# A change to a kernel

A Trainium2 kernel in raw Bass. Each change is traced through the code before it is run; then its result is given, and at the end why.

## The inputs

From the reference program:

~~~python
D_MODEL = 1024
BATCH = 1
SEQ = 256
DEPTH = 2
A_HEADS = 4
A_DK = 64
A_DV = 64
B_HEADS = 8
B_GROUPS = 2
B_HPG = B_HEADS // B_GROUPS
B_DH = 64
C_HEADS = 4
C_DH = 64
MIX_WIDTH = A_HEADS * A_DV + B_HEADS * B_DH + C_HEADS * C_DH
D_FF = 4 * D_MODEL
ROPE_THETA = 500000.0
ROT_DIM = B_DH // 4
EPS = 1e-6
NEG_BIG = -1e30
POS_BIG = 1e30
TINY = 1e-30
HGRN_CHUNK = 64
CMP_BLOCK = 32
CMP_STRIDE = 16
CMP_HIDDEN = 128
SEL_BLOCK = 64
SEL_TOPK = 16
WINDOW = 512
NSA_QBLOCK = 64
FOX_QBLOCK = 128
IN_SPLIT = (
    A_HEADS * A_DK, A_HEADS * A_DK, A_HEADS * A_DV, A_HEADS * A_DV,
    B_HEADS * B_DH,
    B_GROUPS * B_DH, B_GROUPS * B_DH,
    B_GROUPS * B_DH, B_GROUPS * B_DH,
    B_GROUPS * B_DH, B_GROUPS * B_DH,
    3 * B_HEADS,
    C_HEADS * C_DH, C_HEADS * C_DH, C_HEADS * C_DH, C_HEADS,
)
IN_WIDTH = sum(IN_SPLIT)
CTX_LEN = 256
GRID_W = 64
HALF = 0.5
D_FF_2 = 2816
N_ADA = 9
CONV_CH = 384
CONV_K = 31
N_HEADS = 8
Q_LORA = 384
KV_LORA = 256
QK_NOPE = 64
def setup_inputs(seed=0):
    out = dict(first_inputs(seed))
    for name, value in second_inputs(seed + 1).items():
        if name != "x":
            out[name + "_2"] = value
    return out
def setup_inputs(seed=0):
    import zlib
    import numpy as np
    out = dict(_drawn_inputs(seed))
    spreads = {}
    factors = {'norm1_g': 2.701,
     'hgrn_lb_logits': 4.128,
     'hgrn_onorm_g': 7.458,
     'nsa_qn_g': 8.0,
     'nsa_kn_g': 8.0,
     'nsa_cmp_pos': 8.0,
     'fox_qn_g': 8.0,
     'fox_kn_g': 8.0,
     'fox_fb': 54.104,
     'ctx_2': 8.0,
     'c_ctx_2': 3.484,
     'b_ada_2': 5.036,
     'g_ffn1_2': 8.0,
     'g_mix_2': 8.0,
     'b_dw_2': 63.257,
     'ln_g_conv_2': 64.0,
     'ln_b_conv_2': 64.0,
     'b_pw_conv_2': 50.68,
     'g_qnorm_2': 8.0,
     'w_uq_2': 4.855,
     'g_kvnorm_2': 8.0,
     'b_fourier_2': 57.067,
     'b_bgate_2': 41.358,
     'g_ffn2_2': 8.0,
     'g_final_2': 7.745}
    for name, (base, spread) in spreads.items():
        noise = np.random.default_rng([zlib.crc32(name.encode()), seed]).standard_normal(out[name].shape)
        drawn = base * np.exp(spread * noise) if base else spread * noise
        out[name] = jnp.asarray(drawn.astype(out[name].dtype))
    for name, factor in factors.items():
        out[name] = (out[name] * factor).astype(out[name].dtype)
    return out
~~~

## The kernel

This version passes the check below. Parts that the changes do not touch are left out, as marked.

~~~python
from contextlib import ExitStack
import numpy as np
import concourse.bass as bass
from concourse import mybir
F32 = mybir.dt.float32
U32 = mybir.dt.uint32
F32R = mybir.dt.float32r
ALU = mybir.AluOpType
ACT = mybir.ActivationFunctionType
AX_X = mybir.AxisListType.X
P = 128
D = 1024
KT = D // P
T = 256
TT = T // P
DEPTH = 2
EPS = 1e-6
NEG_BIG = -1e30
TINY = 1e-30
DH = 64
LN_SPLIT = 2.0 ** 60
LOG_EXP = "natural_log_exp_and_others"
N_CMP = 15
CMP_L = 32
HG_CHUNK = 64
HG_LEVELS = (32, 16, 8, 4, 2, 1)
FF1 = 4 * D // P
FF2 = 22
CONV_K = 31
PAD = CONV_K // 2
TP = T + 2 * PAD
CT = 3
QH = 8
NOPE = 64
ROPE = 32
QK = NOPE + ROPE
ATTN_SCALE = float(QK) ** -0.5
G4 = 4
COL_GROUP = 32
COL_GROUPS = 4
class Product:
    def __init__(self, chunk, group, n, tiles, split, split0):
        self.chunk, self.group, self.n, self.tiles, self.cpg = chunk, group, n, tiles, len(tiles)
        self.split, self.split0 = split, split0
class Segment:
    def __init__(self, pattern, chunk, times, at):
        self.pattern, self.chunk, self.times, self.at = pattern, chunk, times, at
class Group:
    def __init__(self, m, at, i, per):
        self.m, self.at, self.i, self.per = m, at, i, per
class Unit:
    def __init__(self, kind, tt, h=0, g=0, j=0, first=False, last=False):
        self.kind, self.tt, self.h, self.g, self.j = kind, tt, h, g, j
        self.first, self.last = first, last
SLOTS = 4
SLOT_TILES = 8
def stream_plan():
    plan, chunk, group, split0 = {}, 0, 0, 0
    order = []
    for l in range(DEPTH):
        order += [("in_t", l, 18, (8,), (0,)), ("in_a", l, 7, (8,), ()), ("cmp", l, 2, (8,) * 4, ()),
                  ("ada", l, 72, (8,), ()), ("wo", l, 8, (8,), (0,)),
                  ("up", l, FF1, (8,), (0,)), ("down", l, 8, (8,) * 4, (0, 1, 2, 3))]
    for l in range(DEPTH):
        order += [("ffn1", l, FF2, (8, 8), (0, 1)), ("ffn1_out", l, 8, (8, 8, 6), (1,)),
                  ("conv_in", l, CT, (8, 8), (0, 1)), ("lat_in", l, 10, (8,), (0,)),
                  ("uq", l, QH, (3,), ()), ("uk", l, QH, (2,), ()), ("uv", l, 1, (8,), ()),
                  ("mrg_conv", l, 8, (3, 8), (1,)), ("mrg_four", l, 8, (4, 8), (1,)), ("mrg_mla", l, 8, (4, 8), (1,)),
                  ("mix_out", l, 8, (8,), ()), ("ffn2", l, FF2, (8, 8), (0, 1)),
                  ("ffn2_out", l, 8, (8, 8, 6), (1,))]
    for name, l, n, tiles, split in order:
        plan[name, l] = Product(chunk, group, n, tiles, split, split0)
        chunk += n * len(tiles)
        split0 += n * len(split)
        if name not in ("ada", "uv"):
            group += n
    return plan
PLAN = stream_plan()
def period(chunks):
    return next(n for n in range(2, 2 * SLOTS + 1, 2) if n * chunks % SLOTS == 0)
def segments():
    out, seen, pos = [], {}, 0
    for lin in PLAN.values():
        pattern = lin.tiles if len(set(lin.tiles)) > 1 else lin.tiles[:1]
        times = lin.n * lin.cpg // len(pattern)
        if out and out[-1].pattern == pattern:
            out[-1].times += times
        else:
            out.append(Segment(pattern, pos, times, dict(seen)))
        for w in pattern:
            seen[w] = seen.get(w, 0) + times
        pos += times * len(pattern)
    return out, seen
SEGMENTS, WIDTHS = segments()
CONST_ALL = [("ident", P), ("ones_d", P), ("fold", 2)]
CONST_1 = [("blk64", P), ("rot", P), ("dup", 2 * P), ("rotdup", 2 * P), ("cos", T), ("sin", T),
           ("ccos", 2 * N_CMP), ("csin", 2 * N_CMP), ("causal", P), ("cmask", TT * N_CMP),
           ("cneg", TT * N_CMP), ("own", QH), ("tri", TT * T), ("gtk", TT * T), ("reset", 2 * T), ("lvl", 8 * P)]
CONST_2 = [("ones_ct", P), ("ones_kv", P), ("rot96", P), ("dft_c", 2 * P), ("dft_t", TT * 2 * T), ("mcos", T),
           ("msin", T)]
def columns(items):
    at, out = 0, {}
    for name, n in items:
        out[name] = (at, n)
        at += n
    return out, at
CONST_SETS = [columns(c) for c in (CONST_ALL, CONST_1, CONST_2)]
# ... lines 108 to 111 left out
PARAM_ALL = [("lb", 4), ("cvec", 16), ("gfin", 8), ("bada", 72 * DEPTH)]
PARAM_SETS = [columns(PARAM_ALL), columns([(f"{n}@{l}", c) for l in range(DEPTH) for n, c in PARAM_L1]),
              columns([(f"{n}@@{l}", c) for l in range(DEPTH) for n, c in PARAM_L2])]
def shape_constants():
# ... lines 116 to 137 left out
    def rope(pos):
        ang = (pos.astype(np.float32)[None, :] * inv[:, None]).astype(np.float32)
        cs, sn = np.ones((P, len(pos))), np.zeros((P, len(pos)))
        for b in (0, 8, DH, DH + 8):
            cs[b:b + 8], sn[b:b + 8] = np.cos(ang), np.sin(ang)
        return cs, sn
    c["cos"], c["sin"] = rope(np.arange(T))
    cc, cs = rope(np.arange(N_CMP) * 16 + 31)
    c["ccos"], c["csin"] = np.tile(cc, (1, 2)), np.tile(cs, (1, 2))
# ... lines 147 to 156 left out
    c["reset"] = np.tile((np.arange(2 * T) % HG_CHUNK != 0).astype(float), (P, 1))
# ... lines 158 to 176 left out
    row, col = np.repeat(np.arange(T // 64), 64), np.tile(np.arange(64), T // 64)
# ... lines 178 to 188 left out
def chan(v):
    return v.reshape(-1, P).T
def pack_params(a):
    rows = {}
    def rep(v):
        return np.tile(v.reshape(1, -1), (P, 1))
# ... lines 195 to 199 left out
    for l in range(DEPTH):
        twice = lambda v: np.tile(v.reshape(-1, 1), (2, 1))
        qn, kn = twice(a["nsa_qn_g"][l]), twice(a["nsa_kn_g"][l])
        fq, fk = twice(a["fox_qn_g"][l]), twice(a["fox_kn_g"][l])
        r = {"norm1": chan(a["norm1_g"][l]), "norm2": chan(a["norm2_g"][l]), "onorm": twice(a["hgrn_onorm_g"][l]),
             "qkg": np.concatenate([kn, kn, qn, qn, qn, qn, fq, fq, fk, fk], 1),
             "pos": np.tile(a["nsa_cmp_pos"][l].transpose(2, 0, 1).reshape(DH, -1), (2, 1)),
# ... lines 207 to 223 left out
def tiles(w):
    k, n = w.shape
    m = -(-n // P)
    if n % P:
        w = np.concatenate([w, np.zeros((k, m * P - n), w.dtype)], 1)
    return w.reshape(k // P, P, m, P).transpose(2, 1, 0, 3)
def place(w, at):
    out = np.zeros((w.shape[0], P), w.dtype)
    out[:, at:at + w.shape[1]] = w
    return out
def pack_stream(a):
    out = {w: [] for w in WIDTHS}
    def put(t):
        t = np.ascontiguousarray(t)
        out[t.shape[1]].append(t.reshape(P, -1))
    def halves(t, w):
        for m in range(t.shape[0]):
            for c in range(0, t.shape[2], w):
                put(t[m][:, c:c + w])
    def quads(w):
        t = w.reshape(KT // 2, 2, P, -1, 4 * P).transpose(3, 0, 2, 1, 4)
        for q in range(t.shape[0]):
            for c in range(t.shape[1]):
                put(t[q, c].reshape(P, 8, P))
# ... lines 248 to 255 left out
        for which in range(2):
# ... lines 257 to 264 left out
    def pairs(x, y):
        for m in range(x.shape[0]):
            put(x[m])
            put(y[m])
# ... lines 269 to 294 left out
def channel_major(x):
    return np.ascontiguousarray(x.T.reshape(-1, P, x.shape[0]).transpose(1, 0, 2))
class Semaphores:
    def __init__(self, sem):
# ... lines 299 to 345 left out
        self.att_c = sem("att_c")
        self.att_v = sem("att_v")
        self.att_o = sem("att_o")
        self.stored = sem("stored")
        self.csilu = sem("csilu")
        self.cv_in = sem("cv_in")
        self.cv_done = sem("cv_done")
        self.ln_ms = sem("ln_ms")
        self.ln_cen = sem("ln_cen")
        self.ln_sq = sem("ln_sq")
        self.ln_rs = sem("ln_rs")
        self.ln_n = sem("ln_n")
        self.ln_out = sem("ln_out")
        self.c_sq = sem("c_sq")
        self.c_ms = sem("c_ms")
        self.c_rs = sem("c_rs")
        self.c_n = sem("c_n")
        self.q_rot = sem("q_rot")
        self.q_done = sem("q_done")
        self.kr_rot = sem("kr_rot")
        self.kr_done = sem("kr_done")
        self.v_done = sem("v_done")
        self.f_mm = sem("f_mm")
        self.f_sb = sem("f_sb")
        self.sig_g = sem("sig_g")
        self.silu = sem("silu")
        self.padded = sem("padded")
        self.final = sem("final")
        self.ada_row = sem("ada_row")
        self.ada_t = sem("ada_t")
        self.ada_out = sem("ada_out")
        self.w_hi = sem("w_hi")
        self.w_lo = sem("w_lo")
        self.lo_used = sem("lo_used")
        self.norm_value = sem("norm_value")
        self.norm_hi = sem("norm_hi")
        self.hid_hi = sem("hid_hi")
        self.hid_lo = sem("hid_lo")
        self.split_normed = sem("split_normed")
        self.consts1 = sem("consts1")
        self.mix_hi = sem("mix_hi")
        self.mix_lo = sem("mix_lo")
        self.up_v = sem("up_v")
        self.up_lo = sem("up_lo")
        self.cleared_c = sem("cleared_c")
def kernel_program(nc, streams, consts, params, x_cm, ctx_cm, out_cm, blocks=(1, 2)):
    with ExitStack() as stack:
        free = [-(-nc.sbuf_base // 32) * 32]
        def sb(name, shape, dt=F32):
            at = free[0]
            free[0] += -(-4 * int(np.prod(shape[1:])) // 32) * 32
            assert free[0] <= nc.sbuf_usable_end, name
            return nc.alloc_sbuf_tensor_at(name, shape, dt, offset=at)
        def sem(name):
            return stack.enter_context(nc.semaphore(name))
        ring = sb("ring", [P, SLOTS, SLOT_TILES * P])
        w_hi = sb("w_hi", [P, 2, SLOT_TILES * P], F32R)
        w_lo = sb("w_lo", [P, 2, SLOT_TILES * P], F32R)
        res = sb("res", [P, KT, 2 * T])
        hn_hi = sb("hn_hi", [P, KT, 2 * T], F32R)
        hn_lo = sb("hn_lo", [P, KT, 2 * T], F32R)
        hid = sb("hid", [P, FF2 * 2 * T])
        hid_at = free[0] - 4 * FF2 * 2 * T
        work_at = free[0]
        work = sb("work", [P, 14336])
        up_hi = nc.alloc_sbuf_tensor_at("up_hi", [P, FF1, T], F32R, offset=hid_at)
        up_lo = nc.alloc_sbuf_tensor_at("up_lo", [P, FF1, T], F32R, offset=work_at + 4 * 4608)
# ... lines 413 to 421 left out
        bank = [stack.enter_context(nc.psum_tensor(f"bank{b}", [P, 512], F32)) for b in range(8)]
        def carve(buffer, sizes):
            at, out = 0, []
            for n in sizes:
                out.append(buffer[:, at:at + n])
                at += n
            return out
        def const(k, name, **dims):
            at, n = CONST_SETS[k][0][name]
            v = (con0 if k == 0 else con12)[:, at:at + n]
            return v
        def param(name):
            k = 2 if "@@" in name else 1 if "@" in name else 0
            at, n = PARAM_SETS[k][0][name]
            return (par12 if k else par0)[:, at:at + n]
        limit = sum(x.n * x.cpg for x in PLAN.values()) if 2 in blocks else PLAN["ffn1", 0].chunk
        ident, ones_d = const(0, "ident"), const(0, "ones_d")
        blk64, rot = const(1, "blk64"), const(1, "rot")
# ... lines 440 to 450 left out
        HT = 2 * T
# ... lines 452 to 498 left out
        s = Semaphores(sem)
        def turns(eng, lin, tail=0):
            per = period(lin.cpg)
            first = per if lin.chunk < SLOTS else 0
            end = (lin.n - tail) // per
            if end - first // per < 2:
# ... lines 505 to 507 left out
            for m in range(first):
                yield Group(m, m, 0, per)
            with eng.Fori(first // per, end) as i:
                for j in range(per):
                    yield Group(i * per + j, j, i, per)
            for m in range(end * per, lin.n):
                yield Group(m, m, 0, per)
        def turns_behind(eng, lin):
            per = period(lin.cpg)
            end = (lin.n - 2) // per
            looped = end - 1 >= 2
            for m in range(per if looped else lin.n):
                yield Group(m, m, 0, per), (Group(m - 1, m - 1, 0, per) if m else None)
            if looped:
                with eng.Fori(1, end) as i:
                    for j in range(per):
                        yield Group(i * per + j, j, i, per), Group(i * per + (j - 1), j - 1, i, per)
                for m in range(end * per, lin.n):
                    yield Group(m, m, 0, per), Group(m - 1, m - 1, 0, per)
            yield None, Group(lin.n - 1, lin.n - 1, 0, per)
        def slot_of(lin, g, c):
            return (lin.chunk + g.at * lin.cpg + c) % SLOTS
        def turn_of(lin, g, c):
            return (lin.chunk + g.at * lin.cpg + c) // SLOTS + g.i * (g.per * lin.cpg // SLOTS)
        def wait_weights(pe, lin, g, c):
            pe.wait_ge(landed[slot_of(lin, g, c)], (turn_of(lin, g, c) + 1) * 16)
        def split_number(lin, g, j):
            return lin.split0 + g.at * len(lin.split) + j + g.i * (g.per * len(lin.split))
        def split_high(act, lin, g, j):
            n_split = len(lin.split)
            at = Group(g.m, g.at + j // n_split, g.i, g.per)
            c = lin.split[j % n_split]
            slot, number = slot_of(lin, at, c), split_number(lin, g, j)
            even = (lin.split0 + g.at * n_split + j) % 2
            wait_weights(act, lin, at, c)
            if not (isinstance(number, int) and number < 2):
                act.wait_ge(s.lo_used, number)
            w = lin.tiles[c] * P
            act.activation(w_hi[:, even, 0:w], ring[:, slot, 0:w], ACT.Copy).then_inc(s.w_hi, 1)
        def split_low(eng, lin, g, j):
            n_split = len(lin.split)
            at = Group(g.m, g.at + j // n_split, g.i, g.per)
            c = lin.split[j % n_split]
            slot = slot_of(lin, at, c)
            even = (lin.split0 + g.at * n_split + j) % 2
            number = split_number(lin, g, j)
            eng.wait_ge(s.w_hi, number + 1)
            w = lin.tiles[c] * P
            eng.tensor_tensor(w_lo[:, even, 0:w], ring[:, slot, 0:w], w_hi[:, even, 0:w].bitcast(F32),
                              ALU.subtract).then_inc(s.w_lo, 1)
        def first_split(split, eng, lin):
            split(eng, lin, Group(0, 0, 0, period(lin.cpg)), 0)
        def splits_ahead(split, eng, lin, g, following=None):
            n_split = len(lin.split)
            for j in range(1, n_split + 1):
                if not isinstance(g.m, int) or g.m * n_split + j < lin.n * n_split:
                    split(eng, lin, g, j)
            if following is not None and isinstance(g.m, int) and g.m == lin.n - 1:
                first_split(split, eng, following)
        def wait_split(pe, lin, g, c):
            pe.wait_ge(s.w_lo, split_number(lin, g, lin.split.index(c)) + 1)
        def split_product(pe, lin, g, c, dst, wait_part, x_hi, x_lo, start=True, stop=True, order=None):
            wait_split(pe, lin, g, c)
            number = lin.split0 + g.at * len(lin.split) + lin.split.index(c)
            order = order or range(lin.tiles[c])
            for k in order:
                if g.at == 0:
                    wait_part(0, k)
                mm = pe.matmul(dst, w_lo[:, number % 2, k * P:(k + 1) * P], x_hi(k),
                               start=(start and k == order[0]), stop=False)
                if k == order[0]:
                    mm.then_inc(s.lo_used, 1)
            for k in order:
                high = w_hi[:, number % 2, k * P:(k + 1) * P]
                pe.matmul(dst, high, x_hi(k), start=False, stop=False)
                if g.at == 0:
                    wait_part(1, k)
                mm = pe.matmul(dst, high, x_lo(k), start=False, stop=(stop and k == order[-1]))
            mm.then_inc(used[slot_of(lin, g, c)], 1)
        def normed_hi(w):
            return lambda k: hn_hi[:, k, 0:w]
        def normed_lo(w):
            return lambda k: hn_lo[:, k, 0:w]
        def parity(lin, g):
            return (lin.group + g.at) % 2
        def wait_banks(pe, lin, g):
            before = (lin.group + g.at) // 2 + g.i * (g.per // 2)
            if not (isinstance(before, int) and before == 0):
                pe.wait_ge(drained[parity(lin, g)], before)
        def wait_products(eng, lin, g):
            c = lin.cpg - 1
            eng.wait_ge(used[slot_of(lin, g, c)], turn_of(lin, g, c) + 1)
        def wait_drained(eng, lin, m):
            n = lin.group + m
            eng.wait_ge(drained[n % 2], n // 2 + 1)
        def wait_all_drained(eng, lin):
            for m in range(max(lin.n - 2, 0), lin.n):
                wait_drained(eng, lin, m)
        cs = conds[:, :].rearrange("p (k c) -> p k c", c=COL_GROUP)
        fold = const(0, "fold")
        ADA_QUADS = 72 // 4
        def modulation(l):
            return mods[:, l, :].rearrange("p (n k c) -> p n k c", n=9, k=8)
        def ada_bank(l, q):
            return bank[1 + 2 * ((ADA_QUADS * l + q) % 2)]
        def ada_pe(pe, l, step):
            lin = PLAN["ada", l]
            for m in range(2 * step, min(2 * step + 2, lin.n)):
                g, q, c = Group(m, m, 0, lin.n), m // 4, m % 4
                if c == 0 and ADA_QUADS * l + q >= 2:
                    pe.wait_ge(s.ada_out, ADA_QUADS * l + q - 1)
                wait_weights(pe, lin, g, 0)
# ... lines 620 to 626 left out
            q = (step - 3) // 2
            if step % 2 == 1 and 0 <= q < ADA_QUADS:
                pe.wait_ge(s.ada_row, ADA_QUADS * l + q + 1)
                for j in range(4):
# ... lines 631 to 633 left out
        def ada_act(act, l, step):
            q = (step - 2) // 2
            if step % 2 == 0 and 0 <= q < ADA_QUADS:
                lin = PLAN["ada", l]
                wait_products(act, lin, Group(4 * q + 3, 4 * q + 3, 0, lin.n))
                if ADA_QUADS * l + q >= 1:
                    act.wait_ge(s.ada_t, ADA_QUADS * l + q)
                act.activation(ada_row, ada_bank(l, q)[:, :], ACT.Copy).then_inc(s.ada_row, 1)
        def ada_dve(dve, l, step):
            q = (step - 4) // 2
            if step % 2 == 0 and 0 <= q < ADA_QUADS:
                dve.wait_ge(s.ada_t, ADA_QUADS * l + q + 1)
                c0 = 72 * l + 4 * q
                dve.tensor_tensor(mods[:, l, 8 * q:8 * q + 8].rearrange("p (m c) -> p m c", c=2),
                                  ada_bank(l, q)[:, 0:8].rearrange("p (m c) -> p m c", c=2),
                                  param("bada")[:, c0:c0 + 4].unsqueeze(2).broadcast_to([P, 4, 2]),
                                  ALU.add).then_inc(s.ada_out, 1)
        SHIFT, SCALE, GATE = (0, 3, 6), (1, 4, 7), (2, 5, 8)
        LAST_NORM = 5 * DEPTH
        OUT_LINS = [(a, l) for l in range(DEPTH) for a in ("wo", "down")] + [
            (a, l) for l in range(DEPTH) for a in ("ffn1_out", "mix_out", "ffn2_out")]
        def norm_width(n):
            return T if n < 2 * DEPTH or n >= LAST_NORM - 1 else 2 * T
        def is_split(n):
            return n < LAST_NORM
# ... lines 659 to 678 left out
        def norm_pe(pe, n):
            w = norm_width(n)
            pe.wait_ge(s.squares, KT * (n + 1))
            pe.matmul(bank[7][:, 0:w], ones_d, sumsq[:, 0:w], start=True, stop=True).then_inc(s.mean_sq, 1)
        def norm_low(dve, n, k):
            w = norm_width(n)
            dve.wait_ge(s.norm_hi, KT * n + k + 1)
            l, which = divmod(n - 2 * DEPTH, 3)
            for c in range(w // T):
                t = slice(c * T, (c + 1) * T)
                last = dve.scalar_tensor_tensor(out=hn_lo[:, k, t], in0=sq[:, k, t],
                                                scalar=modulation(l)[:, SHIFT[which], k, c:c + 1],
                                                in1=hn_hi[:, k, t].bitcast(F32), op0=ALU.add, op1=ALU.subtract)
            last.then_inc(s.split_normed, 1)
        EARLY = 6
# ... lines 694 to 717 left out
        def scores(x):
            return bank[4 + x.u % 2]
        def half_scores(x, hh):
            return bank[(4, 5, 0, 2)[2 * (x.u % 2) + hh]]
        def unit_scores(pe, x):
# ... lines 723 to 732 left out
            for hh in range(2):
                rows = slice(hh * DH, hh * DH + DH)
                dst = half_scores(x, hh)[:, 0:x.keys]
                if x.kind == "fox":
                    pe.matmul(dst, qkn[rows, 6 + x.j, q], qkn[rows, 8 + x.j, 0:x.keys], start=True, stop=False)
                else:
                    key = kd[rows, x.g, 0 if x.kind == "slc" else 1, 0:x.keys]
                    pe.matmul(dst, qr[rows, 2 * x.g + x.j, q], key, start=True, stop=False)
            for hh in range(2):
                dst = half_scores(x, hh)[:, 0:x.keys]
                if x.kind == "fox":
                    for st in range(x.kt):
                        pe.matmul(dst, fa[:, st, 2 * x.j + hh, q], gtk[:, st, 0:x.keys], start=False, stop=False)
                mm = pe.matmul(dst[:, x.keys - P:x.keys], ident, causal, start=False, stop=True)
            mm.then_inc(s.att_s, 1)
        def unit_turn(pe, x):
            pe.wait_ge(s.att_p, x.u + 1)
            if x.u >= 1:
                pe.wait_ge(s.att_c, x.u)
            if x.kind == "cmp":
                mm = pe.transpose(bank[6][0:heads_n, 0:P], pr[:, x.u % 2, 0:heads_n], ident)
            else:
                for c in range(2 * x.kt):
                    mm = pe.transpose(bank[6][:, c * P:(c + 1) * P], pr[:, x.u % 2, c * P:(c + 1) * P], ident)
            mm.then_inc(s.att_t, 1)
        VCOL = {"slc": 384, "win": 512, "fox": 640}
        def unit_values(pe, x):
            if x.kind == "cmp":
                return
            pe.wait_ge(s.att_c, x.u + 1)
            if x.first and x.o >= 1:
                pe.wait_ge(s.att_o, x.o)
            if x.kind == "slc":
                h = 4 * x.g + 2 * x.j
                pe.matmul(bank[7][:, 0:P], own_b[0:heads_n, h * DH:(h + 2) * DH], c_pt[0:heads_n, x.tt, :],
                          start=True, stop=False, skip_group_check=True)
            for k in range(x.kt):
                for hh in range(2):
                    head = 2 * x.j + hh if x.kind == "fox" else x.g
                    c0 = VCOL[x.kind] + head * DH
                    mm = pe.matmul(bank[7][hh * DH:(hh + 1) * DH, 0:P], vtok[:, k, c0:c0 + DH],
                                   pt[:, x.v % 2, (hh * x.kt + k) * P:(hh * x.kt + k + 1) * P],
                                   start=(x.kind == "fox" and k == 0), stop=(x.last and k == x.kt - 1),
                                   skip_group_check=True)
            mm.then_inc(s.att_v, 1)
        def attention_pe(pe, l, units):
            unit_scores(pe, units[0])
            for n in range(len(units) + 2):
                if n + 1 < len(units):
                    unit_scores(pe, units[n + 1])
                ada_pe(pe, l, EARLY + n)
                if 1 <= n <= len(units):
                    unit_turn(pe, units[n - 1])
                if n >= 2:
                    unit_values(pe, units[n - 2])
        def unit_max(dve, x):
# ... lines 789 to 791 left out
            if x.kind == "cmp":
                dst = c_sm[:, 0:heads_n].rearrange("p (h k) -> p h k", h=QH)
                pairs_of = c_sm[:, 0:heads_n].rearrange("p (m hh k) -> p m hh k", hh=2, k=N_CMP)
                for hh in range(2):
# ... lines 796 to 799 left out
                dve.drain()
                dve.tensor_reduce(c_max, dst, AX_X, ALU.max)
                dve.drain()
                dve.tensor_tensor(dst, dst, c_max.unsqueeze(2).broadcast_to([P, QH, N_CMP]),
                                  ALU.subtract).then_inc(s.att_m, 1)
                return
# ... lines 806 to 839 left out
        def attention_dve(dve, l, units):
            for n in range(len(units) + 2):
                if n < len(units):
                    unit_max(dve, units[n])
                ada_dve(dve, l, EARLY + n)
                if 1 <= n <= len(units):
                    unit_norm(dve, units[n - 1])
# ... lines 847 to 859 left out
        def unit_copy(act, x):
            act.wait_ge(s.att_t, x.u + 1)
            if x.kind == "cmp":
                act.activation(c_pt[0:heads_n, x.tt, :], bank[6][0:heads_n, 0:P], ACT.Copy).then_inc(s.att_c, 1)
                return
            if x.v >= 2:
                act.wait_ge(s.att_v, x.v - 1)
            n = 2 * x.kt * P
            act.activation(pt[:, x.v % 2, 0:n], bank[6][:, 0:n], ACT.Copy).then_inc(s.att_c, 1)
        def unit_out(act, x):
            if not x.last:
                return
            act.wait_ge(s.att_v, x.v + 1)
            m = 6 + x.j if x.kind == "fox" else 2 + 2 * x.g + x.j
            act.activation(mixt[:, m, x.tt * P:(x.tt + 1) * P], bank[7][:, 0:P],
                           ACT.Copy).then_inc(s.att_o, 1)
        def attention_act(act, l, units):
            for n in range(len(units) + 2):
                if n < len(units):
                    unit_exp(act, units[n])
                if 1 <= n <= len(units):
                    unit_copy(act, units[n - 1])
                if n >= 2:
                    unit_out(act, units[n - 2])
                ada_act(act, l, EARLY + n)
        NL = len(HG_LEVELS)
        HG_STEPS = NL + 3
        MIX_STEPS = EARLY + len(units_block1(0)) + 2
        MIX_ORDER = (2, 3, 4, 5, 6, 7, 0, 1)
        def hg_banks(l, n):
            u = l * HG_STEPS + n
            return u, bank[4 + 2 * (u % 2)], bank[5 + 2 * (u % 2)]
        def hg_decayed(l, n):
            return l * (HG_STEPS - 1) + (n if n < NL + 1 else n - 1)
        def hg_pe(pe, l):
# ... lines 895 to 915 left out
            for kt in range(2):
                for hh in range(2):
                    rows, c0 = slice(hh * DH, hh * DH + DH), 128 + (2 * kt + hh) * DH
                    for tt in range(TT):
                        dst = bank[4][rows, kt * T + tt * P:kt * T + (tt + 1) * P]
                        pe.matmul(dst, vtok[:, tt, c0:c0 + DH], scores_hg[:, hh, kt * 2 + tt, :],
                                  start=True, stop=(tt == 0), skip_group_check=True)
                        if tt == 1:
                            mm = pe.matmul(dst, vtok[:, 0, c0:c0 + DH], scores_far[:, hh, kt, :],
                                           start=False, stop=True, skip_group_check=True)
            mm.then_inc(s.hg_o, 1)
            pe.wait_ge(s.hg_osq, l + 1)
            pe.matmul(bank[5][:, :], blk64, ee, start=True, stop=True).then_inc(s.hg_oms, 1)
        def halves(ap, L):
            v = ap.rearrange("p (b h t) -> p b h t", h=2, t=L)
            return v[:, :, 0, :], v[:, :, 1, :]
        def hg_dve(dve, l):
# ... lines 933 to 965 left out
            for n, L in enumerate(steps):
# ... lines 967 to 981 left out
                else:
# ... lines 983 to 988 left out
                    else:
                        dve.tensor_tensor(er, gr, mid, ALU.subtract).then_inc(s.hg_g, 1)
                if n >= 1 and steps[n - 1] is not None or L == "far":
                    take(n - 1)
                dve.wait_ge(s.hg_e, hg_decayed(l, n) + 1)
                if L == "far":
                    kl, ql = [t.rearrange("p (k h t) -> p k h t", k=2, h=2)[:, :, i, :] for t, i in ((kc, 0), (q8, 1))]
                    eh = ee.rearrange("p (k h t) -> p k h t", k=2, h=2)
                    dst = qk.rearrange("p (k h t) -> p k h t", k=2, h=2)
                    el, er, dl, dr = eh[:, :, 0, :], eh[:, :, 1, :], dst[:, :, 0, :], dst[:, :, 1, :]
                else:
                    kl, ql = halves(kc, L)[0], halves(q8, L)[1]
# ... lines 1001 to 1017 left out
        def hg_act(act, l):
# ... lines 1019 to 1036 left out
            act.activation(hn_hi[:, 0:2, 0:T], mixt[:, 0:2, :], ACT.Copy).then_inc(s.mix_hi, 1)
        def input_product(pe, lin, g, c, dst, norm, w):
            def wait_part(part, k):
                if c == 0:
                    pe.wait_ge((s.norm_hi, s.split_normed)[part], KT * norm + k + 1)
            split_product(pe, lin, g, c, dst, wait_part, normed_hi(w), normed_lo(w))
        def dense_t(pe, lin, norm):
            w = norm_width(norm)
            for g in turns(pe, lin):
                wait_banks(pe, lin, g)
                input_product(pe, lin, g, 0, bank[2 * parity(lin, g)][:, 0:w], norm, w)
        def hid_split_number(lin):
            return [x for x in PLAN.values() if x.split and x.tiles == lin.tiles].index(lin)
        def hidden_product(pe, lin, g, x, w):
            last, row = sum(lin.tiles) - 1, 0
            for c in range(lin.cpg):
                if c in lin.split:
                    split_product(pe, lin, g, c, bank[2 * parity(lin, g)][:, 0:w],
                                  lambda part, k: pe.wait_ge((s.hid_hi, s.hid_lo)[part], KT * hid_split_number(lin) + k + 1),
                                  normed_hi(w), normed_lo(w), start=False, stop=False)
                    row += lin.tiles[c]
                    continue
# ... lines 1059 to 1064 left out
        def block1_pe(pe, l):
# ... lines 1066 to 1097 left out
            for g in turns(pe, lin):
                wait_banks(pe, lin, g)
                pe.wait_ge(s.blocks, 2 * l + g.m + 1)
                for c in range(4):
                    wait_weights(pe, lin, g, c)
                    for i in range(8):
                        mm = pe.matmul(bank[2 * parity(lin, g)][:, 0:2 * N_CMP],
                                       ring[:, slot_of(lin, g, c), i * P:(i + 1) * P],
                                       bc_b[:, (g.m * CMP_L + 8 * c + i) * 2 * N_CMP:(g.m * CMP_L + 8 * c + i + 1) * 2 * N_CMP],
                                       start=(c == 0 and i == 0), stop=(c == 3 and i == 7))
                    mm.then_inc(used[slot_of(lin, g, c)], 1)
            pe.wait_ge(s.rope, 4 * l + 4)
# ... lines 1110 to 1129 left out
            for g in turns(pe, lin):
                wait_banks(pe, lin, g)
                split_product(pe, lin, g, 0, bank[2 * parity(lin, g)][:, 0:T],
                              lambda part, k: pe.wait_ge((s.mix_hi, s.mix_lo)[part], 2 * l + (1 if k >= 2 else 2)),
                              normed_hi(T), normed_lo(T), order=MIX_ORDER)
            norm_pe(pe, 2 * l + 1)
            dense_t(pe, PLAN["up", l], 2 * l + 1)
# ... lines 1137 to 1144 left out
        def block1_act(act, l):
# ... lines 1146 to 1152 left out
            for g, prev in turns_behind(act, lin):
                if g is not None:
                    splits_ahead(split_high, act, lin, g)
                if prev is not None:
                    wait_products(act, lin, prev)
                    act.activation(proj[:, prev.m, :], bank[2 * parity(lin, prev)][:, 0:T],
# ... lines 1159 to 1206 left out
            for g, prev in turns_behind(act, lin):
                if g is not None:
                    splits_ahead(split_high, act, lin, g, PLAN["down", l])
                if prev is not None:
                    wait_products(act, lin, prev)
                    q = parity(lin, prev)
                    act.activation(tmp2[:, q, 0:T], bank[2 * q][:, 0:T], ACT.Relu).then_inc(drained[q], 1)
                    act.drain()
                    if not (isinstance(prev.m, int) and prev.m < 2):
                        act.wait_ge(s.up_lo, prev.m + (FF1 * l - 1))
                    act.activation(tmp3[:, q, 0:T], tmp2[:, q, 0:T], ACT.Square).then_inc(s.up_v, 1)
# ... lines 1218 to 1220 left out
        def after_down(l):
            if l < DEPTH - 1:
                return PLAN["in_t", l + 1]
            return PLAN["ffn1", 0] if 2 in blocks else None
        def norm1_dve(dve, n, gain):
            dve.wait_ge(s.rstd, n + 1)
            for k in range(KT):
                dve.scalar_tensor_tensor(out=sq[:, k, 0:T], in0=res[:, k, 0:T], scalar=gain[:, k:k + 1],
                                         in1=rstd[:, 0:T], op0=ALU.mult, op1=ALU.mult).then_inc(s.norm_value, 1)
            for k in range(KT):
                dve.wait_ge(s.norm_hi, KT * n + k + 1)
                dve.tensor_tensor(hn_lo[:, k, 0:T], sq[:, k, 0:T], hn_hi[:, k, 0:T].bitcast(F32),
                                  ALU.subtract).then_inc(s.split_normed, 1)
        def square(dve, k, c0, c1):
            dve.tensor_tensor(sq[:, 0, c0:c1], res[:, k, c0:c1], res[:, k, c0:c1], ALU.mult)
            dve.drain()
            return dve.tensor_tensor(sumsq[:, c0:c1], sumsq[:, c0:c1], sq[:, 0, c0:c1], ALU.add)
        def add_to_residual(dve, lin, following, context=False):
            dve.drain()
            dve.memset(sumsq, 0.0)
# ... lines 1241 to 1252 left out
        def split_following(dve, lin, g, following):
            if lin.split:
                splits_ahead(split_low, dve, lin, g, following)
            elif following and isinstance(g.m, int) and g.m == lin.n - 1:
                first_split(split_low, dve, following)
        def bounds_dve(dve):
# ... lines 1259 to 1278 left out
        def block1_dve(dve, l):
# ... lines 1280 to 1353 left out
            for g, prev in turns_behind(dve, lin):
                if g is not None:
                    splits_ahead(split_low, dve, lin, g, PLAN["down", l])
                if prev is not None:
                    q = parity(lin, prev)
                    dve.wait_ge(s.up_v, prev.m + (FF1 * l + 1))
# ... lines 1360 to 1389 left out
        def seqs(l):
            return 2 if l < DEPTH - 1 else 1
        def both(ap, w):
            return ap[:, 0:w].rearrange("p (s t) -> p s t", t=T)
# ... lines 1394 to 1406 left out
        def latent_scores(pe, x):
            pe.wait_ge(s.att_e, x.u - 1)
            for j in range(x.heads):
                mm = pe.matmul(scores(x)[:, j * x.keys:(j + 1) * x.keys],
                               q2[0:QK, x.h + j, x.tt * P:(x.tt + 1) * P],
                               k2[0:QK, x.h + j, x.key0:x.key0 + x.keys], start=True, stop=True)
            mm.then_inc(s.att_s, 1)
        def latent_turn(pe, x):
            pe.wait_ge(s.att_p, x.u + 1)
            pe.wait_ge(s.att_c, x.u)
            for k in range(4):
                mm = pe.transpose(bank[6][:, k * P:(k + 1) * P], pr[:, x.u % 2, k * P:(k + 1) * P], ident)
            mm.then_inc(s.att_t, 1)
        def latent_values(pe, x):
            pe.wait_ge(s.att_c, x.u + 1)
            pe.wait_ge(s.att_o, x.o - 1 if x.heads == 1 else x.o)
            kt = 4 // x.heads
            for j in range(x.heads):
                h = x.h + j
                rows = slice((h % 2) * DH, (h % 2) * DH + DH)
                for k in range(kt):
                    mm = pe.matmul(bank[7][rows, 0:P], v2[:, x.key0 // P + k, h * DH:(h + 1) * DH],
                                   pt[:, x.u % 2, (j * kt + k) * P:(j * kt + k + 1) * P],
                                   start=(k == 0), stop=(k == kt - 1), skip_group_check=True)
            mm.then_inc(s.att_v, 1)
        def latent_max(dve, x):
            dve.wait_ge(s.att_s, x.u + 1)
            dve.wait_ge(s.att_e, x.u - 1)
            at = 2 * (x.u % 2)
            dve.tensor_reduce(mx[:, at:at + x.heads], scores(x)[:, :].rearrange("p (j k) -> p j k", j=x.heads),
                              AX_X, ALU.max)
            dve.drain()
            dve.tensor_scalar(negmx[:, at:at + x.heads], mx[:, at:at + x.heads], -ATTN_SCALE, None,
                              ALU.mult).then_inc(s.att_m, 1)
        def latent_norm(dve, x):
            dve.wait_ge(s.att_e, x.u + 1)
            at = 2 * (x.u % 2)
            dve.reciprocal(rcp[:, at:at + x.heads], smu[:, at:at + x.heads])
            dve.drain()
            for j in range(x.heads):
                c = slice(j * x.keys, (j + 1) * x.keys)
                last = dve.tensor_scalar(pr[:, x.u % 2, c], pr[:, x.u % 2, c], rcp[:, at + j:at + j + 1], None,
                                         ALU.mult)
            last.then_inc(s.att_p, 1)
        def latent_exp(act, x):
            act.wait_ge(s.att_m, x.u + 1)
            act.wait_ge(s.att_t, x.u - 1)
            at = 2 * (x.u % 2)
            for j in range(x.heads):
                c = slice(j * x.keys, (j + 1) * x.keys)
                last = act.activation(pr[:, x.u % 2, c], scores(x)[:, c], ACT.Exp, scale=ATTN_SCALE,
                                      bias=negmx[:, at + j:at + j + 1], accum_out=smu[:, at + j:at + j + 1])
            last.then_inc(s.att_e, 1)
        def latent_copy(act, x):
            act.wait_ge(s.att_t, x.u + 1)
            act.wait_ge(s.att_v, x.v - 1)
            act.activation(pt[:, x.u % 2, :], bank[6][:, :], ACT.Copy).then_inc(s.att_c, 1)
        def latent_out(act, x):
            act.wait_ge(s.att_v, x.v + 1)
            rows = slice((x.h % 2) * DH, (x.h % 2) * DH + DH) if x.heads == 1 else slice(0, P)
            act.activation(att[rows, x.h // 2, x.tt * P:(x.tt + 1) * P], bank[7][rows, 0:P],
                           ACT.Copy).then_inc(s.att_o, 1)
        def gated_norm_dve(dve, l, which):
            n = 2 * DEPTH + 3 * l + which
            w = norm_width(n)
            dve.wait_ge(s.rstd, n + 1)
            for k in range(KT):
                for c in range(w // T):
                    t = slice(c * T, (c + 1) * T)
                    last = dve.scalar_tensor_tensor(out=sq[:, k, t], in0=res[:, k, t], scalar=gs[:, which, k, c:c + 1],
                                                    in1=rstd[:, t], op0=ALU.mult, op1=ALU.mult)
                last.then_inc(s.norm_value, 1)
            for k in range(KT):
                norm_low(dve, n, k)
# ... lines 1481 to 1496 left out
        def ffn_pe(pe, l, which):
            n = 2 * DEPTH + 3 * l + which
            w = norm_width(n)
            lin = PLAN["ffn1" if which == 0 else "ffn2", l]
            norm_pe(pe, n)
            gated_pair(pe, lin, n, w)
            wait_all_drained(pe, lin)
            lin = PLAN["ffn1_out" if which == 0 else "ffn2_out", l]
            for g in turns(pe, lin):
                wait_banks(pe, lin, g)
                hidden_product(pe, lin, g, lambda k: hid2[:, k, 0:w], w)
        def gated_pair(pe, lin, n, w):
            for g in turns(pe, lin):
                wait_banks(pe, lin, g)
                for c in range(2):
                    input_product(pe, lin, g, c, bank[2 * parity(lin, g) + c][:, 0:w], n, w)
        def ffn_act(act, l, which):
# ... lines 1514 to 1522 left out
            out = PLAN["ffn1_out" if which == 0 else "ffn2_out", l]
            if not out.split:
                return
            first_split(split_high, act, out)
# ... lines 1527 to 1532 left out
        def after_ffn(l, which):
            if which == 0:
                return PLAN["conv_in", l]
            return PLAN["ffn1", l + 1] if l < DEPTH - 1 else None
        def ffn_dve(dve, l, which):
# ... lines 1538 to 1542 left out
            for g in turns(dve, lin, tail=2):
# ... lines 1544 to 1547 left out
                dve.tensor_tensor(hid2[:, g.m, 0:w], bank[2 * q + 1][:, 0:w], tmp2[:, q, 0:w],
                                  ALU.mult).then_inc(drained[q], 1)
            if out.split:
                first_split(split_low, dve, out)
                for k in range(KT):
# ... lines 1553 to 1557 left out
        def fourier_steps(l):
            first = [(1, c, tt, gp) for c in range(seqs(l)) for tt in range(TT) for gp in range(2)]
            steps = first + [(2, g, 0, 0) for g in range(G4)]
            u0 = sum(len(fourier_steps(i)) for i in range(l))
            return [(u0 + n,) + x for n, x in enumerate(steps)]
        def fourier_pe(pe, l):
            wait_all_drained(pe, PLAN["lat_in", l])
            for u, stage, a, tt, gp in fourier_steps(l):
                b = bank[4 + u % 2]
# ... lines 1567 to 1582 left out
        def fourier_act(act, l):
            for u, stage, a, tt, gp in fourier_steps(l):
                act.wait_ge(s.f_mm, u + 1)
                b = bank[4 + u % 2]
                if stage == 1:
                    act.activation(f1[:, a, tt, 2 * gp:2 * gp + 2, :], b[:, :].rearrange("p (g c) -> p g c", g=2),
                                   ACT.Copy).then_inc(s.f_sb, 1)
                else:
                    act.activation(four[:, a, 0:seqs(l) * T], b[:, 0:seqs(l) * T], ACT.Copy).then_inc(s.f_sb, 1)
        BRANCHES = (("mrg_conv", 3, 0), ("mrg_four", 4, 16), ("mrg_mla", 4, 8))
# ... lines 1593 to 1605 left out
        def after_branch(l, b):
            return PLAN[BRANCHES[b + 1][0], l] if b < 2 else None
        def branch_act(act, l, b, g):
            name, _, tile0 = BRANCHES[b]
            w = seqs(l) * T
            lin = PLAN[name, l]
            bias = param(f"bbg@@{l}").rearrange("p (m c) -> p m c", c=1)
            splits_ahead(split_high, act, lin, g, after_branch(l, b))
            wait_products(act, lin, g)
            act.activation(tmp2[:, parity(lin, g), 0:w], bank[2 * parity(lin, g) + 1][:, 0:w], ACT.Sigmoid,
                           bias=bias[:, g.m + tile0, :]).then_inc(s.sig_g, 1)
        def branch_dve(dve, l, b, g):
# ... lines 1618 to 1631 left out
            else:
                dve.drain()
                dve.tensor_tensor(mrg[:, g.m, 0:w], mrg[:, g.m, 0:w], tmp4[q][:, 0:w],
                                  ALU.add).then_inc(drained[q], 1)
        def between_units(branch, eng, l, n):
            if 0 <= n < 2 * KT:
                branch(eng, l, n // KT, Group(n % KT, n % KT, 0, period(2)))
# ... lines 1639 to 1797 left out
        def block2_dve(dve, l):
# ... lines 1799 to 1865 left out
            for u in range(4):
# ... lines 1867 to 1872 left out
                dve.drain()
                dve.tensor_tensor(dst, dst, t3, ALU.add).then_inc(s.q_done, 1)
                dve.drain()
            units = units_block2(l)
# ... lines 1877 to 1888 left out
        def pad_pool(pool, l):
            wait_all_drained(pool, PLAN["ffn1_out", l])
            if l >= 1:
                pool.wait_ge(s.padded, l)
            pool.memset(cvp_b, 0.0).then_inc(s.padded, 1)
        block = stack.enter_context(nc.Block())
        @block.sync
        def _(sp):
            for seg in SEGMENTS:
# ... lines 1898 to 1902 left out
                def load(k, at, i):
                    for c, w in enumerate(seg.pattern):
                        chunk = seg.chunk + at * n_pat + c
                        slot, turn = chunk % SLOTS, chunk // SLOTS + i * (per * n_pat // SLOTS)
                        if not (isinstance(turn, int) and turn == 0):
                            sp.wait_ge(used[slot], turn)
                        number = k * seg.pattern.count(w) + (seg.at.get(w, 0) + seg.pattern[:c].count(w))
                        sp.dma_start(ring[:, slot, 0:w * P], streams[w][number]).then_inc(landed[slot], 16)
                first = per if seg.chunk < SLOTS else 0
                for k in range(min(first, times)):
# ... lines 1913 to 1927 left out
        def _(pe):
            pe.wait_ge(s.consts, 48)
            pe.wait_ge(s.csilu, 1)
            for l in range(DEPTH):
                block1_pe(pe, l)
            if 2 in blocks:
                for l in range(DEPTH):
                    block2_pe(pe, l)
                norm_pe(pe, LAST_NORM)
# ... lines 1937 to 1985 left out
        def _(pool):
            pool.wait_ge(s.consts, 48)
            for l in range(DEPTH):
                block1_pool(pool, l)
            if 2 in blocks:
                for l in range(DEPTH):
                    pad_pool(pool, l)
                    for g in turns(pool, PLAN["lat_in", l]):
                        split_low(pool, PLAN["lat_in", l], g, 0)
def kernel(**inputs):
# ... lines 1996 to 2002 left out
    def given(name, v):
        arrays[name] = _np.ascontiguousarray(v)
        return nc.dram_tensor(name, v.shape, _mybir.dt.from_np(v.dtype), kind="ExternalInput").ap()
# ... lines 2006 to 2010 left out
    out_cm = nc.dram_tensor("out_cm", (P, KT, T), F32, kind="ExternalOutput").ap()
# ... lines 2012 to 2015 left out
~~~

## The check

Each version is built for the chip and then run in the instruction-level simulator with its race detector on. The run must end, and the outputs must be finite and agree with the reference within bounds. A version can fail by a data race, a semaphore race, a deadlock, NaN or inf, wrong values, a read of memory that it has not written, or a refusal by the build. The simulator fills memory that was never written with NaN and refuses most reads of bytes that still belong to an earlier tile.

## Change 1, to the kernel above

~~~diff
--- before.py
+++ after.py
@@ -376,7 +376,8 @@
         self.ada_out = sem("ada_out")
         self.w_hi = sem("w_hi")
         self.w_lo = sem("w_lo")
-        self.lo_used = sem("lo_used")
+        self.hi_begun = sem("hi_begun")
+        self.lo_begun = sem("lo_begun")
         self.norm_value = sem("norm_value")
         self.norm_hi = sem("norm_hi")
         self.hid_hi = sem("hid_hi")
@@ -541,7 +542,7 @@
             even = (lin.split0 + g.at * n_split + j) % 2
             wait_weights(act, lin, at, c)
             if not (isinstance(number, int) and number < 2):
-                act.wait_ge(s.lo_used, number)
+                act.wait_ge(s.lo_begun, number - 1)
             w = lin.tiles[c] * P
             act.activation(w_hi[:, even, 0:w], ring[:, slot, 0:w], ACT.Copy).then_inc(s.w_hi, 1)
         def split_low(eng, lin, g, j):
@@ -552,6 +553,8 @@
             even = (lin.split0 + g.at * n_split + j) % 2
             number = split_number(lin, g, j)
             eng.wait_ge(s.w_hi, number + 1)
+            if not (isinstance(number, int) and number < 2):
+                eng.wait_ge(s.hi_begun, number)
             w = lin.tiles[c] * P
             eng.tensor_tensor(w_lo[:, even, 0:w], ring[:, slot, 0:w], w_hi[:, even, 0:w].bitcast(F32),
                               ALU.subtract).then_inc(s.w_lo, 1)
@@ -564,25 +567,29 @@
                     split(eng, lin, g, j)
             if following is not None and isinstance(g.m, int) and g.m == lin.n - 1:
                 first_split(split, eng, following)
-        def wait_split(pe, lin, g, c):
-            pe.wait_ge(s.w_lo, split_number(lin, g, lin.split.index(c)) + 1)
         def split_product(pe, lin, g, c, dst, wait_part, x_hi, x_lo, start=True, stop=True, order=None):
-            wait_split(pe, lin, g, c)
             number = lin.split0 + g.at * len(lin.split) + lin.split.index(c)
+            count = split_number(lin, g, lin.split.index(c)) + 1
             order = order or range(lin.tiles[c])
+            def high(k):
+                return w_hi[:, number % 2, k * P:(k + 1) * P]
+            pe.wait_ge(s.w_hi, count)
             for k in order:
                 if g.at == 0:
                     wait_part(0, k)
-                mm = pe.matmul(dst, w_lo[:, number % 2, k * P:(k + 1) * P], x_hi(k),
-                               start=(start and k == order[0]), stop=False)
+                mm = pe.matmul(dst, high(k), x_hi(k), start=(start and k == order[0]), stop=False)
                 if k == order[0]:
-                    mm.then_inc(s.lo_used, 1)
+                    mm.then_inc(s.hi_begun, 1)
             for k in order:
-                high = w_hi[:, number % 2, k * P:(k + 1) * P]
-                pe.matmul(dst, high, x_hi(k), start=False, stop=False)
                 if g.at == 0:
                     wait_part(1, k)
-                mm = pe.matmul(dst, high, x_lo(k), start=False, stop=(stop and k == order[-1]))
+                pe.matmul(dst, high(k), x_lo(k), start=False, stop=False)
+            pe.wait_ge(s.w_lo, count)
+            for k in order:
+                mm = pe.matmul(dst, w_lo[:, number % 2, k * P:(k + 1) * P], x_hi(k), start=False,
+                               stop=(stop and k == order[-1]))
+                if k == order[0]:
+                    mm.then_inc(s.lo_begun, 1)
             mm.then_inc(used[slot_of(lin, g, c)], 1)
         def normed_hi(w):
             return lambda k: hn_hi[:, k, 0:w]
~~~

### Trace

**Step 1. The hunks.**
- Semaphores: `lo_used` goes; `hi_begun` and `lo_begun` come, one more in all.
- `split_high`: the guard on writing `w_hi[:, even]` becomes `act.wait_ge(s.lo_begun, number - 1)`.
- `split_low`: a new wait `eng.wait_ge(s.hi_begun, number)` before writing `w_lo[:, even]`.
- `wait_split` is removed; its `w_lo` wait moves into `split_product`, after two loops.
- `split_product`: order becomes high·x_hi, high·x_lo, low·x_hi. `hi_begun` rises on the first high matmul and `lo_begun` on the first low one; `used` stays on the last matmul.

**Step 2. PSUM flags.** Does the group still open once and close once? `start=(start and k == order[0])` sits on the first high matmul and `stop=(stop and k == order[-1])` on the last low one. With `MIX_ORDER` these are k=2 and k=1. `hidden_product` passes False for both. The same three products are summed. Closed.

**Step 3. Operand waits.** At `g.at == 0`, loop 1 waits part 0 for every k before reading `x_hi(k)`, and loop 2 waits part 1 before `x_lo(k)`. Loop 3 rereads `x_hi`, already waited for. For `mix_hi` and `mix_lo` the thresholds 2l+1 and 2l+2 are met in the same order. Closed by `wait_part(0, k)` and `wait_part(1, k)`.

**Step 4. Reuse of `w_hi`.** Split N overwrites the half of split N-2. `lo_begun >= N-1` means that product N-2 finished its first low matmul. Its high matmuls come earlier on PE, and the Trainium skill's TensorE page states that matmuls start and complete in program order, so those reads are over. `split_low(N-2)` also reads that half on another engine; its `w_lo` increment was meant to precede that low matmul through `pe.wait_ge(s.w_lo, count)`. This holds only if the count is reached by the right increment; step 7 returns to it.

**Step 5. Reuse of `w_lo`.** `hi_begun >= N` means that product N-1's first high matmul is complete, hence all low matmuls of product N-2. PE is done with the half. For N=2 the wait is 2: products 0 and 1 have begun. For N=0 and N=1 it is skipped. Closed for PE's reads by the new wait.

**Step 6. Deadlock.** `split_low(N)` waits on product N-1's first matmul, which needs `w_hi >= N`, part 0 and free banks. Before the change, split N's high half waited on product N-1's first low matmul, a stronger condition. `lo_begun >= N-1` is likewise weaker than product N-1 having begun. In `turns_behind` at m, split m+1 needs product m begun, and that needs the banks of m-2, drained at trip m-1. No cycle follows.

**Step 7. Who increments `w_lo`, and in what order?** There is one counter `s.w_lo`, but more than one engine runs `split_low`. The pool queue runs `split_low(pool, PLAN["lat_in", l], g, 0)`. `split_following` runs `splits_ahead(split_low, dve, ...)`, and the visible FFN code runs `first_split(split_low, dve, out)`.

Numbers: block 1 has 18+8+32+32 = 90 splits per layer, 180 for two. `ffn1` takes 180 to 223, `ffn1_out` 224 to 231, `conv_in` 232 to 237, `lat_in` 238 to 247. After that comes `mrg_conv` at 248.

The printed pool block has, for block 2, only `pad_pool` and the `lat_in` splits, so split 237 is not on the pool queue; `split_following` points to DVE. Split 238 is on pool.

Before the change, `split_high(238)` waited `lo_used >= 238`. That means product 237's first low matmul was done, and this matmul sat behind `w_lo >= 238`. So split 237's increment preceded the pool's increment for 238. The handover between engines rested on this chain.

After the change:
- ACT's split 238 waits `lo_begun >= 237`: product 236's first low matmul, which needs `w_lo >= 237`, splits 0 to 236.
- Pool's split 238 waits `w_hi >= 239` and `hi_begun >= 238`. The latter is product 237's first high matmul, which waits only `w_hi >= 238`.

Neither wait passes through split 237's low half. PE reaches `pe.wait_ge(s.w_lo, 238)` for product 237 with the counter at 237. Either the split 237 increment or the pool's split 238 increment raises it to 238.

**Step 8. Could something else order them?** `pad_pool` waits for `ffn1_out` drains and `padded`, both before `conv_in`'s products end. `turns` yields groups; part of it is left out, but the yielded calls add no wait. `block2_act` is left out, so whether ACT waits for product 237 before splitting 238 is not visible. The helper's shape argues against it: `splits_ahead` issues the following product's first split at `g.m == lin.n - 1`, and `branch_act` calls it before `wait_products`. At m=2 of `conv_in` that would be split 237 (j=1) and then 238, with no product wait between.

**Step 9. Consequence.** If pool is first, PE reads `w_lo[:, 1]` for product 237 while its subtraction is pending: stale rows and unordered bytes. In usual timing DVE finishes first, since split 237 needs only product 236's start while 238 needs its end. The values would then come out right, but the wait can be met by different increments. The handover 247 to 248, pool to another engine, is another place to check, though more work lies between. `block1_pool` is left out.

**Step 10. Ring slots.** `used` comes after the low matmuls, hence after the `w_lo` wait; the slot is safe wherever that count is honest.

**Step 11. Weighing.** Flags, operand waits and progress hold up, and the buffer halves wherever the `w_lo` count is honest. The shared `w_lo` counter loses the order between its incrementing engines at 237 and 238. A race detector would meet this at the `w_lo >= 238` wait first, as a semaphore race, with the data race on `w_lo` behind it. The doubt left is the unseen ACT order around `conv_in`. The forecast is a semaphore race.

Verdict before the run: it fails with a semaphore race (chance of passing: 17 in 100).

### Result

The version failed with a semaphore race.

~~~text
SemaphoreRace: Pool (I-16705) increments semaphore 189:w_lo from 238 to 239 and is not ordered after PE (I-5456)'s wait for it >= 238, which can be met by DVE (I-14684) (incremented it to 238) and also by this update: on hardware the wait may pass after either.
~~~

## Trying a fix

Step 7 found it: Pool's I-16705 is split 238, raising `w_lo` to 239. DVE's I-14684 raised it to 238, PE's I-5456 waits for 238. Each `split_low` must follow the preceding split's `w_lo` increment; a wait there covers every handover.

~~~diff
--- before.py
+++ after.py
@@ -556,4 +556,5 @@
             if not (isinstance(number, int) and number < 2):
                 eng.wait_ge(s.hi_begun, number)
+                eng.wait_ge(s.w_lo, number)
             w = lin.tiles[c] * P
             eng.tensor_tensor(w_lo[:, even, 0:w], ring[:, slot, 0:w], w_hi[:, even, 0:w].bitcast(F32),
~~~

Split 238 now starts only after `w_lo` reaches 238, so Pool's increment is ordered after those that PE's wait counted. Split 248 gets the same order, as do the second layer's handovers. Each wait looks only to earlier splits, as the old `lo_used` chain did, so no cycle appears. No buffer or semaphore is added. The doubt left is an unreached fault in the later products or left-out lines. Chance of passing: 87 in 100.

The patched version passed the check.

The run confirms that the wait orders Pool's split after DVE's. On a chip the patched version was not run. It cures the fault, and gives up overlap between neighbouring low halves at a handover. "Each `split_low` must follow" is stricter than the rule: an increment ordered after PE's wait is safe too, and splits of one engine already follow queue order. "Covers every handover" holds only from number 2 on, since the guard skips number 1; the engines that make splits 0 and 1 are in left-out lines. Which engine makes split 248 rests on left-out lines too.

## Why change 1 failed

An increment that a `>=` wait does not count is safe when it is ordered after that wait, or after the increments that the wait counted. The race message names the first half of this rule; the patch rests on the second. In the passing kernel `act.wait_ge(s.lo_used, number)` in `split_high` put each increment from number 2 on after PE's wait for the count before it. The change leaves Pool's split 238 with neither order. If Pool is first, PE can read `w_lo[:, 1]` before DVE has written it, so a chip would be harmed in that timing (not run).

The trace in hindsight. The forecast of a semaphore race was right, and by the true cause. Step 7 decided it, and its recount holds.

Step 8 rested on the left-out `block2_act`, and step 7's DVE for 237 on partly printed helpers. The message settles both: DVE supplies that count, and no hidden wait orders Pool. The second handover in step 9, 247 to 248, is not named in the message, so whether it raced is not shown; the patched version guards it too, since its wait stands in `split_low` for all numbers from 2 on.

To carry over. When a consumer's wait is moved later or a guard between producers is weakened, check each place where a shared counter passes from one incrementing engine to another, and trace whether the new engine's first increment still follows either the old engine's last increment or the consumer's wait that does not count the new one.
